# A change to a kernel

A Trainium2 kernel in raw Bass. Each change is traced through the code before it is run; then its result is given, and at the end why.

## The inputs

From the reference program:

~~~python
D_MODEL = 1024
BATCH = 1
SEQ = 1024
DEPTH = 1
CHUNK = 64
HEAD_DIM = 64
A_Q_HEADS = 8
A_KV_HEADS = 2
A_GROUP = A_Q_HEADS // A_KV_HEADS
A_WINDOW = 128
A_BAND = A_WINDOW // CHUNK
B_HEADS = 8
B_LEFT_CHUNKS = 8
B_BAND = B_LEFT_CHUNKS + 1
B_REL_CLIP = 256
T5_BUCKETS = 32
T5_MAX_DIST = 128
D_FF = 4 * D_MODEL
EPS = 1e-6
SCALE = HEAD_DIM ** -0.5
NEG = -1e30
A_Q_W = A_Q_HEADS * HEAD_DIM
A_KV_W = A_KV_HEADS * HEAD_DIM
B_W = B_HEADS * HEAD_DIM
MIX_W = A_Q_W + B_W
IN_W = A_Q_W + 2 * A_KV_W + 3 * B_W
kernel_name = "hybrid_swa_sink_chunked_relbias_block"
_drawn_inputs = setup_inputs
def setup_inputs(seed: int = 0) -> dict:
    key = jax.random.key(seed)
    ks = jax.random.split(key, 14)
    f32 = jnp.float32
    nrm = lambda k, shp, sc: jax.random.normal(k, shp, f32) * sc
    return {
        "x": nrm(ks[0], (BATCH, SEQ, D_MODEL), 1.0),
        "w_in": nrm(ks[1], (DEPTH, D_MODEL, IN_W), D_MODEL ** -0.5),
        "b_in": nrm(ks[2], (DEPTH, IN_W), 0.02),
        "w_out": nrm(ks[3], (DEPTH, MIX_W, D_MODEL), MIX_W ** -0.5),
        "sinks": nrm(ks[4], (DEPTH, A_Q_HEADS), 0.5),
        "t5_bias": nrm(ks[5], (T5_BUCKETS, A_Q_HEADS), 0.2),
        "rel_table": nrm(ks[6], (DEPTH, 2 * B_REL_CLIP + 1, B_HEADS), 0.2),
        "g_pre_mix": 1.0 + nrm(ks[7], (DEPTH, D_MODEL), 0.05),
        "g_post_mix": 1.0 + nrm(ks[8], (DEPTH, D_MODEL), 0.05),
        "g_pre_mlp": 1.0 + nrm(ks[9], (DEPTH, D_MODEL), 0.05),
        "g_post_mlp": 1.0 + nrm(ks[10], (DEPTH, D_MODEL), 0.05),
        "w_up": nrm(ks[11], (DEPTH, D_MODEL, D_FF), D_MODEL ** -0.5),
        "w_down": nrm(ks[12], (DEPTH, D_FF, D_MODEL), D_FF ** -0.5),
    }
def setup_inputs(seed=0):
    import zlib
    import numpy as np
    out = dict(_drawn_inputs(seed))
    spreads = {}
    factors = {'sinks': 8.0}
    for name, (base, spread) in spreads.items():
        noise = np.random.default_rng([zlib.crc32(name.encode()), seed]).standard_normal(out[name].shape)
        drawn = base * np.exp(spread * noise) if base else spread * noise
        out[name] = __import__('jax').numpy.asarray(drawn.astype(out[name].dtype))
    for name, factor in factors.items():
        out[name] = (out[name] * factor).astype(out[name].dtype)
    return out
~~~

## The kernel

This version passes the check below. Parts that the changes do not touch are left out, as marked.

~~~python
import math
from contextlib import ExitStack
import numpy as np
import concourse.bass as bass
from concourse import mybir
P = 128
D = 1024
SEQ = 1024
T = SEQ // P
KT = D // P
HD = 64
FF = 4 * D
# ... lines 13 to 23 left out
A_STEPS = 4 * T
# ... lines 25 to 46 left out
MADE = {cp: n + 1 for n, cp in enumerate(SEQUENCE)}
# ... lines 48 to 75 left out
def parts_made(p):
    return max(n + 1 for n, part in enumerate(PARTS) if part[0] == p)
def chunk_made(c):
    return max(MADE[c, p] for p in STEADY)
def place(n):
    if n < A_STEPS:
# ... lines 82 to 87 left out
def paired(n):
    return A_STEPS + 2 <= n < PAIRED and n % T < 4
def filled(n):
    if n < 0:
        return 0
    if n < 14:
        return -(-128 * (n + 1) // 14)
    if n < A_STEPS:
        return 128 + -(-40 * (n - 13) // 18)
    return min(168 + 4 * (n - 31), 8 * HALVES)
def halves_done(n):
    return [m for m in range(HALVES) if filled(n - 1) < 8 * (m + 1) <= filled(n)]
def step_of(triple):
    return min(n for n in range(STEPS) if filled(n) > triple)
def split_step(j):
    if j < 6:
        return (3, 11, 14, 17, 23, 32)[j]
    done = step_of(8 * (V_HALVES + 2 * (j - 1)) - 1)
    return done + 3
def chunks_of(n):
    nk = keys_of(n)
    if n < A_STEPS:
        return [(0, 4, True)] if n % 2 and n // 2 not in TURNED_A else []
    if turned_b(n):
        return [(nk, nk, True)] if nk < B_KEYS else [(nk, 4, True), (nk + 4, 1, False)]
    if nk < B_KEYS:
        return [(0, nk, True), (nk, nk, False)]
    return [(0, 4, True), (4, 4, True), (8, 2, n >= LATE - 1)]
TURNED_B = range(A_STEPS + 2, LATE - 2)
def turned_b(n):
    return n in TURNED_B
def turns_until(n):
    return min(max(n - TURNED_B[0], 0), len(TURNED_B))
def scored_first(n):
    return n % 2 == 1 and n % T > 4 and n < LATE
def fill_bank(m):
    return 4 + m % 2 if m < SINGLE else 4
EXCHANGED = (4, 5, 6, 7)
KX = KT - len(EXCHANGED)
SPLIT_WITH = ((), (1,), (2,), (3, 4), (5,), (6,), (7,), ())
def column_done(k):
    return 2 * (k + 1) if k < 2 else k + 3
def rows_squared(k):
    return sum(len(SQUARED[j]) for j in range(k))
ROW_SQUARED = [n + 1 + max(0, k - EXCHANGED[0] + 1) for k in range(KT) for n in SQUARED[k]]
def blocks_squared(k):
    return rows_squared(k) + k - EXCHANGED[0] + 1
def chunks_until(n):
    return sum(len(chunks_of(m)) for m in range(n))
def chunk_banks():
    banks, last = {}, {}
    for n in range(STEPS):
        for c in range(len(chunks_of(n))):
            if n >= LATE - 1:
                bank = (6, 4, 5)[(len(banks) + A_STEPS // 2) % 3]
            elif turned_b(n):
                bank = 5 if paired(n) and n % T == 1 else (6, 5)[c]
            else:
                bank = 6 if n < A_STEPS else (6, 5, 6)[c]
            banks[n, c] = bank, last.get(bank)
            last[bank] = n, c
    return banks
def copied(n, c):
    by_act = chunks_of(n)[c][2]
    return (0 if by_act else len(TURNED_A)) + sum(d[2] == by_act for m in range(n) for d in chunks_of(m)) + sum(d[2] == by_act for d in chunks_of(n)[:c + 1])
# ... lines 153 to 158 stand in the diff
    rel = np.arange(LA) - 255
    n = np.abs(rel)
    large = 8 + (np.log(np.maximum(n, 1).astype(np.float32) / np.float32(8)) / np.float32(math.log(16))
                 * np.float32(8)).astype(np.int32)
    b = np.where(rel > 0, 16, 0) + np.where(n < 8, n, np.minimum(large, 15))
    cuts = [0] + [j for j in range(1, LA) if b[j] != b[j - 1]] + [LA]
    return [(cuts[r], cuts[r + 1], int(b[cuts[r]])) for r in range(len(cuts) - 1)]
def build(nc, x, w_in, b_in, w_out, sinks, t5, rel, g_pre_mix, g_post_mix, g_pre_mlp, g_post_mlp,
          w_up, w_down, out):
    ctx = ExitStack()
    base = -(-nc.sbuf_base // 64) * 64
    def sb(name, kb, shape, dt=F32):
        return nc.alloc_sbuf_tensor_at(name, shape, dt, offset=base + int(kb * 1024))
    def sem(name):
        return ctx.enter_context(nc.semaphore(name))
    with ctx:
        x_hi = sb("x_hi", 0, [P, KT, SEQ], F32R)
        x_lo = sb("x_lo", 32, [P, KT, SEQ], F32R)
        v_tok = sb("v_tok", 64, [P, VW // 64, T, 64])
        q_hi, q_lo, k_hi, k_lo = ([sb(f"{n}{s}", 84 + 16 * s + 4 * i, [P, SEQ], F32R) for s in range(2)]
                                  for i, n in enumerate(("bq_hi", "bq_lo", "bk_hi", "bk_lo")))
        ak_hi = sb("ak_hi", 100, [P, SEQ], F32R)
        ak_lo = sb("ak_lo", 104, [P, SEQ], F32R)
        aq_hi, aq_lo = ([sb(f"{n}{s}", at + 4 * i, [P, SEQ], F32R) for s, at in enumerate((108, 184, 192, 138.25))]
                        for i, n in enumerate(("aq_hi", "aq_lo")))
        bias_b = sb("bias_b", 116, [P, 2, 2, B_KEYS * P])
        bias_a = [sb(f"bias_a{p // 2}", at, [P, 2, 2, 3 * 64])[:, p % 2]
                  for q, at in ((0, 122), (2, 129.0625)) for p in (q, q + 1)]
        score_a = [sb(f"score_a{n}", at, [P, 4, 3 * 64 + 1]) for n, at in enumerate((126.03125, 122))]
        prob_a = [sb(f"prob_a{n}", at, [P, 4, P]) for n, at in enumerate((132.0625, 204))]
        turn_in_a = [sb(f"turn_in_a{n}", at, [P, 4 * P]) for n, at in enumerate((108, 110))]
        probT_a = [sb(f"probT_a{n}", at, [P, 4, P]) for n, at in enumerate((134.0625, 136.0625))]
        v_odd = (sb("v_odd0", 125.03125, [P, 2, 2, 64]), sb("v_odd1", 166.25, [P, 2, 3, 64]), sb("v_odd2", 121, [P, 2, 2, 64]))
        prob_b = sb("prob_b", 126.0625, [P, 4, B_KEYS * P])
        probT_b = sb("probT_b", 136.0625, [P, 4, B_KEYS * P])
        tmp = sb("tmp", 146.25, [P, 2, 512])
        w_raw, wf_lo, wf_hi = ([sb(f"{n}{s}", 150.25 + 8 * s + at, [P, KT, P], dt) for s in range(2)]
                               for n, at, dt in (("w_raw", 0, F32), ("wf_lo", 0, F32R), ("wf_hi", 4, F32R)))
        mix = sb("mix", 168, [P, 2, T, 4, P])
        turn_in = [sb(f"turn_in{n}", at, [P, B_KEYS * P]) for n, at in enumerate((64, 204))]
        rrow = sb("rrow", 200, [P, SEQ])
        bv = sb("bv", 204, [P, VW])
        xraw = sb("xraw", 168, [P, KX, T, P])
        w1_raw = sb("w1_raw", 64, [P, KT, FIRST_TILES * P])
        w1_lo = sb("w1_lo", 64, [P, KT, FIRST_TILES * P], F32R)
        w1_hi = sb("w1_hi", 126, [P, KT, FIRST_TILES * P], F32R)
        rcols = sb("rcols", 80, [P, SEQ])
        sq = sb("sq", 150.25, [P, 2, KX, P])
        sel = sb("sel", 154.25, [P, P])
        parts = sb("parts", 154.75, [P, len(EXCHANGED), 32])
        quarters = sb("quarters", 121.5, [P, 32])
        sq_blocks = [sb(f"sq_blocks{n}", at, [P, SEQ]) for n, at in enumerate((155.25, 122, 188 if KX == 3 else 184))]
        wv_hi = [sb(f"wv_hi{k}", at, [P, VW], F32R) for k, at in enumerate((84, 86.5, 89, 91.5, 94, 96.5, 116, 118.5))]
        wv_raw, wv_lo = ([sb(f"{n}{k}", at, [P, VW], dt)
                          for k, at in enumerate((160.25, 162.75, 138.5, 141, 143.5, 192, 194.5, 197))]
                         for n, dt in (("wv_raw", F32), ("wv_lo", F32R)))
        x_blocks = {k: sb(f"x_blocks{k}", at, [P, SEQ]) for k, at in zip(EXCHANGED, (188, 92, 76, 108))}
        x_turned = {k: sb(f"x_turned{k}", at, [P, SEQ]) for k, at in zip(EXCHANGED, (192, 112, 116, 76))}
        bv_cols = sb("bv_cols", 121, [P, 32])
        bv_rows = sb("bv_rows", 121.25, [P, 32])
        relrow = sb("relrow", 100, [8, 520])
        brow = sb("brow", 102.25, [8, LB])
        t5row = sb("t5row", 105.5, [8, 32])
        arow = sb("arow", 106, [8, LA])
# ... lines 223 to 225 left out
        def unit(name, u, shape, dt=F32):
# ... lines 227 to 273 left out
        nmax, rsum, rinv = ([small[:, at + 4 * n:at + 4 * n + 4] for at in (82, 124)] for n in range(3))
# ... lines 275 to 278 left out
        ps = ctx.enter_context(nc.psum_tensor("ps", [P, 8, 512], F32))
# ... lines 280 to 288 left out
        def load_first_weights(eng, g):
            k0, k1 = ((0, 1), (1, 3), (3, KT))[g]
            eng.dma_start(w1_raw[:, k0:k1, 0:P], w_in[AK, :, k0:k1, :]).then_inc(s_w1[g], 16)
            for hh in range(2):
# ... lines 293 to 295 left out
                else:
                    for p in range(2):
                        at = P + P * p + 64 * hh
                        eng.dma_start(w1_raw[:, k0:k1, at:at + 64], w_in[2 * hh, :, k0:k1, 64 * p:64 * p + 64]
# ... lines 300 to 313 left out
        def bias_of(e):
            at = (13, 1, 3, 2, 4)[e] if e < 5 else 5 + (e - 5) // 2 + 4 * is_key(e)
            return bcol[:, at:at + 1]
# ... lines 317 to 320 left out
        def pair_operands(n):
            p = place(n)[0]
            if n < A_STEPS:
                return (*tile_buffers(1 + p), ak_hi, ak_lo)
            return (*tile_buffers(5 + 2 * (p - 4)), *tile_buffers(6 + 2 * (p - 4)))
        def score_of(n, hh):
            if n < A_STEPS:
# ... lines 328 to 340 left out
        def chunk_copy(n, c):
            first, count, by_act = chunks_of(n)[c]
            nk = keys_of(n)
            if n < A_STEPS:
# ... lines 345 to 432 left out
        s_mix = sem("mix_stored")
# ... lines 434 to 538 left out
        def _(sp):
# ... lines 540 to 599 left out
            def exchange_step(n):
# ... lines 601 to 604 left out
                if n < TURNED_B[2]:
                    sp.wait_ge(s_pv, A_STEPS)
# ... lines 607 to 674 left out
            sp.wait_ge(s_pv, A_STEPS)
            load_bias(5)
            for n in range(A_STEPS + 1, LATE):
# ... lines 678 to 916 left out
        def _(act):
# ... lines 918 to 946 left out
                        nc.scalar.activation(x_hi[:, k, cols], ps[:, 6 * k + h], ACT.Copy, scale=g1[:, k:k + 1]
                                             ).then_inc(s_xhi, 1)
                        if k == 0 and h == 0:
                            first_hi(0)
                else:
                    if k in EXCHANGED:
                        square_blocks(k)
                    act.wait_ge(s_xt, column_done(k))
                    nc.scalar.activation(x_hi[:, k], column(k), ACT.Copy, scale=g1[:, k:k + 1]).then_inc(s_xhi, 1)
                for j in SPLIT_WITH[k]:
                    first_hi(j)
                for n in SQUARED[k]:
                    square_rows(n)
                if k == KT - 1:
                    for j in range(4):
                        value_hi(j)
                    act.wait_ge(s_ss1, len(EXCHANGED) + 3)
                    nc.scalar.activation(std1, ss1, ACT.Sqrt, bias=epsc, scale=1.0 / D).then_inc(s_std1, 1)
                    act.wait_ge(s_ch1, 1 + STEP)
                    for t in range(T // 2, T):
                        last = nc.scalar.activation(rcols[:, t * P:(t + 1) * P], ones[:], ACT.Copy, scale=rs1[:, t:t + 1])
                    last.then_inc(s_rcol, 1)
            def tile_hi(i):
                e, h = half_tile(i)
                act.wait_ge(s_et, i + 1)
                if e == 0:
                    act.wait_ge(s_rowst, 32)
                elif e in USERS:
                    act.wait_ge(s_qk, USERS[e])
                nc.scalar.activation(tile_buffers(e)[0][:, h * 512:h * 512 + 512], tmp[:, i % 2], ACT.Identity,
                                     bias=bias_of(e)).then_inc(s_ehi, 1)
            value_hi(4)
            act.wait_ge(s_rowp, 1)
            nc.scalar.activation(rrow[:], two(6), ACT.Copy).then_inc(s_row, 1)
            for k in range(5, KT):
                value_hi(k)
            act.wait_ge(s_bsc, 1)
            for i in range(2 * FIRST_TILES):
                tile_hi(i)
            nc.scalar.activation(spare[:, 3:4], epsc, ACT.Exp)
            def copy_chunk(n, c):
                act.wait_ge(s_pt, chunks_until(n) + c + 1)
                if n >= 4:
                    act.wait_ge(s_pv, n - 3 if n < A_STEPS else n - 1)
                dst, src = chunk_copy(n, c)
                nc.scalar.activation(dst, src, ACT.Copy).then_inc(s_pta, 1)
            def exp(n, hh):
                act.wait_ge(s_nm, 2 * n + hh + 1)
                slot = 2 * (n % 2) + hh
                if n < A_STEPS:
                    src = dst = score_a[turn(n // 2)][:, slot, columns_of(n)[0]:]
                    act.wait_ge(s_sc, n // 2 + 1)
                elif hh == 0 and turned_b(n):
                    src, dst = key_blocks(score_of(n, 0)), quarters_first(sent_probs(n))
                    if turned_b(n - 2):
                        act.wait_ge(*exchanged(n - 2))
                else:
                    src = dst = prob_of(n, hh)[:, first_column(n):]
                if n >= 2:
                    act.wait_ge(s_ri, 2 * (n - 2) + hh + 1)
                nc.scalar.activation(dst, src, ACT.Exp, bias=nmax[turn(n // 2)][:, slot:slot + 1],
                                     scale=-1.0, accum_out=rsum[turn(n // 2)][:, slot:slot + 1]).then_inc(s_exp, 1)
            def normalize(n):
                at = 2 * (n % 2)
# ... lines 1011 to 1021 stand in the diff
                last.then_inc(s_mix, 1)
            def store_mix(g):
                act.wait_ge(s_pv, 4 * g + 4)
                t = 4 * (g % 2)
                nc.scalar.activation(mix[:, 1, t:t + 4, g // 2 - 4], blocks(ps[:, 7, :]), ACT.Copy).then_inc(s_mix, 1)
            def wo_high(k):
                act.wait_ge(s_in[k], (64 if k in EXCHANGED else 16) + (32 if k < 4 else 16))
                nc.scalar.activation(wo_hi[:, k], wo_raw[:, k], ACT.Copy).then_inc(s_wohi, 1)
            def mix_hi(pos):
                nc.scalar.activation(blocks4(mixr_hi, pos), mix[:, :, ORDER[pos]], ACT.Copy).then_inc(s_mh, 1)
            def splits(n):
                for j in range(FILL_TILES):
                    if split_step(j) == n:
                        act.wait_ge(s_win[j % 2], 32 + 16 * (j // 2))
                        nc.scalar.activation(wf_hi[j % 2][:], w_raw[j % 2][:], ACT.Copy).then_inc(s_whi0, 1)
            def tiles_hi(halves):
                for m in halves:
                    if m >= V_HALVES:
                        tile_hi(m - V_HALVES + 2 * FIRST_TILES)
            for n in range(0, 2 * T, 2):
                for m in (n, n + 1):
                    for hh in range(2):
                        exp(m, hh)
                if n and chunks_of(n - 1):
                    copy_chunk(n - 1, 0)
                if n and n % 4 == 0:
                    store_first_mix(n)
                splits(n)
                tiles_hi(halves_done(n - 1))
                tiles_hi(halves_done(n))
                splits(n + 1)
            for n in range(2 * T, A_STEPS, 4):
                tiles_hi(halves_done(n - 1))
                for m in range(n, n + 4):
                    for hh in range(2):
                        exp(m, hh)
                    if m == n + 1 and chunks_of(n - 1):
                        copy_chunk(n - 1, 0)
                store_first_mix(n)
                tiles_hi(halves_done(n))
                splits(n)
                if chunks_of(n + 1):
                    copy_chunk(n + 1, 0)
                for m in (n + 1, n + 2):
                    splits(m)
                    tiles_hi(halves_done(m))
                splits(n + 3)
            for n in range(A_STEPS, STEPS + 3):
                if n == A_STEPS + 2:
                    store_first_mix(n + 2)
                elif n % 4 == 2:
                    store_mix((n - 6) // 4)
                if A_STEPS < n < LATE and not paired(n - 1) and not scored_first(n):
                    copy_chunk(n - 1, 0)
                if n == LATE:
                    tiles_hi(halves_done(n - 1))
                if n < STEPS and not (paired(n) and n % 2):
                    for m in (n, n + 1) if paired(n) else (n,):
                        for hh in range(2):
                            exp(m, hh)
                        if scored_first(m):
                            copy_chunk(m - 1, 0)
                        if turned_b(m):
                            normalize(m)
                if n == A_STEPS:
# ... lines 1087 to 1101 left out
                if n == STEPS - 2:
                    act.wait_ge(s_mix, 16)
# ... lines 1104 to 1185 left out
            act.wait_ge(s_mix, 17)
# ... lines 1187 to 1278 left out
            for n in range(STEPS2):
# ... lines 1280 to 1286 left out
                if q == 0:
                    part = (c >= 2) + (c >= 4) + (c >= 6) + (c >= 9)
                    act.wait_ge(s_w11[part], 16 * (2, 2, 2, 3, 7)[part])
# ... lines 1290 to 1324 left out
        def _(dve):
# ... lines 1326 to 1437 left out
            def scores_a(n):
# ... lines 1439 to 1447 left out
                for hh in range(2):
# ... lines 1449 to 1451 left out
                    at = 6 + 4 * turn(r) + slot
                    nc.vector.memset(spare[:, at:at + 1], 0.0)
# ... lines 1454 to 1457 left out
            def turn_a(r):
                if r not in TURNED_A:
                    return
                m = turned_a(r)
                dve.wait_ge(s_hb[m % 2], 80 + 64 * (m // 2 + 1))
                if r >= 2:
                    dve.wait_ge(s_pv, 2 * r - 2)
                sent = turn_in_a[r % 2][:] if r in DIRECT_A else first_probs(r).rearrange("p h n -> p (h n)")
                nc.vector.transpose(probT_a[r % 2].rearrange("p h n -> p (h n)"), sent).then_inc(s_ptd, 1)
# ... lines 1467 to 1491 left out
            def scores(n):
# ... lines 1493 to 1497 left out
                if n == A_STEPS:
                    dve.wait_ge(s_p, 2 * A_STEPS)
                elif n > A_STEPS:
# ... lines 1501 to 1511 left out
            def normalize(n, hh):
                at = 2 * (n % 2) + hh
# ... lines 1514 to 1516 left out
                else:
                    dve.wait_ge(s_p, 2 * (n - 2) + hh + 1 if n < A_STEPS + 2 else probs_made(n - 2, hh))
                nc.vector.reciprocal(rinv[0][:, at:at + 1], rsum[0][:, at:at + 1]).then_inc(s_ri, 1)
# ... lines 1520 to 1524 left out
                nc.vector.tensor_scalar(prob_of(n, hh)[:, c0:c1], prob_of(n, hh)[:, c0:c1], rinv[0][:, at:at + 1],
                                        None, ALU.mult).then_inc(s_p, 1)
            def copy_chunk(n, c):
                dve.wait_ge(s_pt, chunks_until(n) + c + 1)
                if n >= 2:
                    dve.wait_ge(s_pv, n - 1)
                dst, src = chunk_copy(n, c)
                nc.vector.tensor_copy(dst, src).then_inc(s_ptd, 1)
            def turn_probs(n):
                dve.wait_ge(*exchanged(n))
                dve.wait_ge(s_pv, n - 1)
                cols = slice(0, keys_of(n) * P)
                nc.vector.transpose(prob_t(n, 0)[:, cols], turn_in[n % 2][:, cols]).then_inc(s_tb, 1)
            def copies_of(n):
                for c in range(len(chunks_of(n))):
                    if not chunks_of(n)[c][2]:
                        copy_chunk(n, c)
            def wo_low(k):
                dve.wait_ge(s_wohi, k + 1)
                nc.vector.tensor_tensor(wo_lo[:, k], wo_raw[:, k], wo_hi[:, k].bitcast(F32), ALU.subtract).then_inc(s_wolo, 1)
            def mix_lo(pos):
                dve.wait_ge(s_mh, pos + 1)
                nc.vector.tensor_tensor(blocks4(mixr_lo, pos), mix[:, :, ORDER[pos]],
                                        blocks4(mixr_hi, pos).bitcast(F32), ALU.subtract).then_inc(s_ml, 1)
            def splits(n):
                for j in range(FILL_TILES):
                    if split_step(j) == n:
                        dve.wait_ge(s_whi0, j + 1)
                        nc.vector.tensor_tensor(wf_lo[j % 2][:], w_raw[j % 2][:], wf_hi[j % 2][:].bitcast(F32), ALU.subtract
                                                ).then_inc(s_wlo0, 1)
            def take(halves):
                for m in halves:
                    if m < V_HALVES:
                        dve.wait_ge(s_fill, m + 1)
                        values(2 + m // 2, m % 2, 4 + m % 2)
                    else:
                        tile_scaled(m - V_HALVES + 2 * FIRST_TILES)
            def take_low(halves):
                for m in halves:
                    if m >= V_HALVES:
                        tile_lo(m - V_HALVES + 2 * FIRST_TILES)
            for n in range(0, 2 * T, 2):
                if n != LATE_TILE:
                    take(halves_done(n - 1))
                scores_a(n)
                scores_a(n + 1)
                if n < 12:
                    take(halves_done(n))
                if n in TURNED_FIRST:
                    turn_a(TURNED_FIRST[n])
                normalize_a(n)
                if n == LATE_TILE:
                    take(halves_done(n - 1)[:1])
                splits(n)
                if n == LATE_TILE:
                    take(halves_done(n - 1)[1:])
                take_low(halves_done(n - 1))
                if n >= 12:
                    take(halves_done(n))
                take_low(halves_done(n))
                if n in TURNED_LAST:
                    turn_a(TURNED_LAST[n])
                splits(n + 1)
            for n in range(2 * T, A_STEPS, 4):
                take(halves_done(n - 1))
                for m in range(n, n + 4):
                    scores_a(m)
# ... lines 1592 to 1597 stand in the diff
                    turn_a(n // 2 - 1)
                normalize_a(n + 2)
                take_low(halves_done(n))
                splits(n)
                for m in (n + 1, n + 2):
                    take(halves_done(m))
# ... lines 1604 to 1616 stand in the diff
                if n >= LATE or n == A_STEPS + 2:
                    copies_of(n - 1)
                if paired(n) and n % T == 2:
                    scores(n + 1)
                if n < STEPS and not (paired(n) and n % 2):
                    for hh in range(2):
                        normalize(n, hh)
                if turned_b(n - 1):
                    turn_probs(n - 1)
                if n < LATE and n != A_STEPS + 2 and not paired(n - 1):
                    copies_of(n - 1)
                if paired(n) and n % T == 0:
                    scores(n + 1)
                if paired(n) and n % 2 == 0:
                    for hh in range(2):
                        normalize(n + 1, hh)
                if paired(n) and n % 2:
                    copies_of(n - 1)
                    copies_of(n)
                if n < LATE:
                    take_low(done)
                splits(n)
                if n == STEPS - 1:
                    mix_lo(0)
                if n == STEPS:
                    for k in range(KT):
                        wo_low(k)
            def transposed(pos):
                g, j = group(pos)
                cols = slice(j * P, (j + 1) * P)
                if g == 0:
                    dve.wait_ge(s_b1hi, j + 1)
                    nc.vector.tensor_tensor(b1_lo[:, :, cols], raw[:, j % 2], b1_hi[:, :, cols].bitcast(F32), ALU.subtract
                                            ).then_inc(s_b1lo, 1)
                    return
                form_t1(pos)
                form_t2(pos)
                form_t34(pos)
            def turn_blocks(pos):
                s = pos % 2
                dve.wait_ge(s_hb[s], hb0[s] + 64 * (pos // 2 + 1))
                raws = sum(ORDER[i] < 4 for i in range(pos))
                if raws:
                    dve.wait_ge(s_raw, KT * raws)
                if pos - raws:
                    dve.wait_ge(s_b22, pos - raws)
                    dve.wait_ge(s_tt1, pos - raws)
                nc.vector.transpose(two(4), hs[:, s]).then_inc(s_t2, 1)
            def form_t1(pos):
                j = ORDER[pos] - 4
                dve.wait_ge(s_t2, pos + 1)
                dve.wait_ge(s_raw, KT * (j + 1))
                for k in range(KH):
                    last = nc.vector.scalar_tensor_tensor(
                        out=b_raw[5][:, k, j * P:(j + 1) * P], in0=turned(pos)[:, k * P:(k + 1) * P], scalar=g2[:, k:k + 1],
                        in1=raw[:, j % 2, k], op0=ALU.mult, op1=ALU.subtract)
                last.then_inc(s_tt1, 1)
            def form_t2(pos):
                j = ORDER[pos] - 4
                cols = slice(j * P, (j + 1) * P)
                dve.wait_ge(s_tt1, j + 1)
                dve.wait_ge(s_b22, j + 1)
                nc.vector.tensor_tensor(b_raw[6][:, :, cols], b_raw[3][:, :, cols], b_raw[5][:, :, cols], ALU.subtract
                                        ).then_inc(s_ts2, 1)
# ... lines 1681 to 1903 left out
            def scale_group0(half):
                t = half // 2
                if half == 0:
                    dve.wait_ge(s_gf, 16)
                dve.wait_ge(s_ssf, t + 1)
                cols = slice(half % 2 * HALF, half % 2 * HALF + HALF)
# ... lines 1910 to 1928 left out
            def normalise(b):
# ... lines 1930 to 1943 left out
                for part in (slice(HALF, D), slice(0, HALF)) if b == 3 else (slice(0, D),):
                    nc.vector.scalar_tensor_tensor(out=xf[4 + b][:, part], in0=yg[:, b, part], scalar=rs,
                                                   in1=xf[4 + b][:, part], op0=ALU.mult, op1=ALU.add).then_inc(s_olast, 1)
# ... lines 1947 to 1999 left out
        def _(pe):
# ... lines 2001 to 2076 left out
                if t == 0:
                    pe.wait_ge(s_row, 1)
                else:
                    pe.wait_ge(s_et, 2)
                for k in range(KT):
                    if t == 0:
                        pe.wait_ge(s_wvlo, k + 1)
                    for b in range(2):
                        last = value_products(t, b, 6 - 2 * t + b, k)
                last.then_inc(s_v01, 1)
            def scaled_when(m):
                return 2 * FIRST_TILES + m - V_HALVES + 1
            def fill(n):
                m, k = n // KT, n % KT
                if k == 0 and m < V_HALVES + 2:
                    pe.wait_ge(s_vst, 3 + m)
                elif k == 0:
                    pe.wait_ge(s_et, scaled_when(m - (2 if m < SINGLE else 1)))
                if m < V_HALVES:
                    last = value_products(2 + m // 2, m % 2, 4 + m % 2, k)
                else:
                    j, h = (m - V_HALVES) // 2, m % 2
                    if k == 0 and h == 0:
                        pe.wait_ge(s_wlo0, j + 1)
                    cols = slice(h * 512, h * 512 + 512)
                    last = three(ps[:, fill_bank(m), :], wf_hi[j % 2][:, k], wf_lo[j % 2][:, k], x_hi[:, k, cols], x_lo[:, k, cols],
                                 k == 0, k == KT - 1)
                if k == KT - 1:
                    last.then_inc(s_fill, 1)
            def scores_a(n):
                p, t = place(n)
                if n == 0:
                    pe.wait_ge(s_elo, 6)
                elif t == 0 and p >= 2:
                    pe.wait_ge(s_elo, (8, 10)[p - 2])
                if n >= 4 and n % 2 == 0:
                    pe.wait_ge(s_nm, 2 * n - 4)
                qh, ql, kh, kl = pair_operands(n)
                tok = slice(t * P, (t + 1) * P)
                keys = slice(max(t * P - 64, 0), (t + 1) * P)
                for i, (q, k) in enumerate(((qh, kh), (qh, kl), (ql, kh))):
                    for hh in range(2):
                        rows = slice(64 * hh, 64 * hh + 64)
                        last = pe.matmul(score_of(n, hh), q[rows, tok], k[rows, keys], start=(i == 0), stop=(i == 2))
                last.then_inc(s_qk, 1)
            def transposes_a(n):
                if n // 2 in TURNED_A:
                    return
                bank, former = CHUNK_BANKS[n + 1, 0]
                if former is not None:
                    pe.wait_ge(s_pta, copied(*former))
                pe.wait_ge(s_p, 2 * n + 4)
                for hh in range(2):
                    for i in range(2):
                        at = (2 * hh + i) * P
                        last = pe.transpose(ps[:, bank, at:at + P], first_probs(n // 2)[:, 2 * i + hh], ident[:])
                last.then_inc(s_pt, 1)
            def weigh_a(n):
                r, t = n // 2, place(n)[1]
                if r in TURNED_A:
                    pe.wait_ge(s_ptd, turned_a(r) + 1)
                else:
                    pe.wait_ge(s_pta, copies(n + 1, True))
                if r < T:
# ... lines 2141 to 2154 stand in the diff
                            probs = probT_a[r % 2].rearrange("p h n -> p (h n)").rearrange("p (c h j) -> p h c j", c=4, j=32)[
                                :, slice(hh, 4, 2), :, 16 * half:16 * half + 16]
                        last = pe.matmul(out_, values, probs, start=True, stop=True)
                last.then_inc(s_pv, 2)
            def scores(n):
                p, t = n // T, n % T
                nk = keys_of(n)
                first = (t + 1 - nk) * P
                if t == 0:
                    pe.wait_ge(s_elo, (14, 18, 22, 26)[p - 4])
                if not (paired(n) and n % 2):
                    pe.wait_ge(s_nm, 2 * n)
                    if turned_b(n - 1):
                        pe.wait_ge(s_exp, 2 * n - 1)
                qh, ql, kh, kl = pair_operands(n)
                tok = slice(t * P, (t + 1) * P)
                parts = 2 if nk * P > 512 else 1
                width = nk * P // parts
                for c in range(parts):
                    keys = slice(first + c * width, first + (c + 1) * width)
                    for i, (q, k) in enumerate(((qh, kh), (qh, kl), (ql, kh))):
                        for hh in range(2):
                            rows = slice(64 * hh, 64 * hh + 64)
                            last = pe.matmul(score_of(n, hh)[:, c * width:(c + 1) * width], q[rows, tok], k[rows, keys],
                                             start=(i == 0), stop=(i == 2))
                last.then_inc(s_qk, 1)
            def transposes(n, c):
                start, count, by_act = chunks_of(n)[c]
                nk = keys_of(n)
                bank, former = CHUNK_BANKS[n, c]
                c0 = first_column(n)
                if former is None:
                    if bank == 4:
                        pe.wait_ge(s_et, 2 * (FIRST_TILES + FILL_TILES))
                    elif bank == 5:
                        pe.wait_ge(s_et, scaled_when(SINGLE - 2))
                else:
                    pe.wait_ge(s_pta if chunks_of(former[0])[former[1]][2] else s_ptd, copied(*former))
                pe.wait_ge(s_p, probs_made(n, (start + count - 1) // nk))
                for i in range(count):
                    hh, k = (start + i) // nk, (start + i) % nk
                    last = pe.transpose(ps[:, bank, i * P:(i + 1) * P], prob_of(n, hh)[:, c0 + k * P:c0 + (k + 1) * P], ident[:])
                last.then_inc(s_pt, 1)
            def weigh(n):
                p, t = n // T, n % T
                nk = keys_of(n)
                pe.wait_ge(s_pta, copies(n, True))
                if copies(n, False):
                    pe.wait_ge(s_ptd, copies(n, False))
                if turned_b(n):
                    pe.wait_ge(s_tb, tb0 + turns_until(n + 1))
                if n % 4 == 0:
                    pe.wait_ge(s_mix, n // 4 + 1)
                for k in range(nk):
                    for hh in range(2):
                        out_ = ps[64 * hh:64 * hh + 64, 7, (t % 4) * P:(t % 4) * P + P]
                        if hh == 0 and turned_b(n):
                            out_ = out_.rearrange("p (j c) -> p c j", c=4)
                        last = pe.matmul(out_, v_tok[:, 2 + 2 * (p - 4) + hh, t + 1 - nk + k],
                                         weighed_probs(n, hh, k), start=(k == 0), stop=(k == nk - 1))
                last.then_inc(s_pv, 1)
            def first_out(k):
                pe.wait_ge(s_wohi, k + 1)
                for blk in range(2):
                    pe.matmul(ps[:, blk, :], mixr_hi[:, 1, k], wo_hi[:, k, blk * 512:blk * 512 + 512],
                              start=(k == 0), stop=False)
# ... lines 2221 to 2230 stand in the diff
                        transposes_a(n - 2)
                    if m == first + (14 if n < 12 else 7):
                        transposes_a(n)
                    fill(m)
            for n in range(A_STEPS, STEPS + 1):
                first, end = min(filled(n - 1), 8 * HALVES), filled(min(n, STEPS - 1))
                if n < STEPS and not (paired(n) and n % 2):
                    scores(n)
                if paired(n) and n % 2 == 0:
                    scores(n + 1)
                if A_STEPS + 2 < n < LATE and n % 2:
# ... lines 2242 to 2256 stand in the diff
                    if n % T == 1:
                        transposes(n, 0)
                elif not paired(n - 1):
                    for c in range(min(2, len(chunks_of(n - 1)))):
                        transposes(n - 1, c)
                for m in range(first, end):
                    if m == first + 3 and n % T == 3:
                        transposes(n, 0)
                    elif m == first + 2 and len(chunks_of(n - 1)) == 3:
                        transposes(n - 1, 2)
                    fill(m)
                if first + 2 >= end and len(chunks_of(n - 1)) == 3:
                    transposes(n - 1, 2)
                if n >= LATE:
                    weigh(n - 2)
                if n == STEPS - 1:
                    pe.wait_ge(s_nm, 2 * STEPS)
                    pe.wait_ge(s_mh, 1)
                    first_out(0)
                    first_out(1)
            first_out(2)
            weigh(STEPS - 1)
            pe.wait_ge(s_ml, 1)
            for k in range(KT):
                pe.wait_ge(s_wolo, k + 1)
                for blk in range(2):
                    cols = slice(blk * 512, blk * 512 + 512)
                    if k < 3:
                        pe.matmul(ps[:, blk, :], mixr_hi[:, 1, k], wo_lo[:, k, cols], start=False, stop=False)
                        pe.matmul(ps[:, blk, :], mixr_lo[:, 1, k], wo_hi[:, k, cols], start=False, stop=False)
                    else:
                        last = three(ps[:, blk, :], mixr_hi[:, 1, k], mixr_lo[:, 1, k], wo_hi[:, k, cols], wo_lo[:, k, cols],
                                     False, k == KT - 1)
            last.then_inc(s_y, 1)
            def out_tile(pos):
                s = pos % 2
                pe.wait_ge(s_mh, pos + 1)
                pe.wait_ge(s_ml, pos + 1)
                if pos >= 2:
                    pe.wait_ge(s_yn, pos - 1)
                for blk in range(2):
                    cols = slice(blk * 512, blk * 512 + 512)
                    for k in range(KT):
                        last = three(ps[:, 2 * s + blk, :], mixr_hi[:, 1 - s, k], mixr_lo[:, 1 - s, k],
                                     wo_hi[:, k, cols], wo_lo[:, k, cols], k == 0, k == KT - 1)
                last.then_inc(s_y, 1)
            def out_tile_low(pos):
                s = pos % 2
                pe.wait_ge(s_mh, pos + 1)
                pe.wait_ge(s_yn, pos - 1)
                for blk in range(2):
                    for k in range(KT):
                        last = pe.matmul(ps[:, 2 * s + blk, :], mixr_hi[:, 1 - s, k],
                                         wo_lo[:, k, blk * 512:blk * 512 + 512], start=(k == 0), stop=False)
                return last
            def out_tile_high(pos):
                s = pos % 2
                pe.wait_ge(s_ml, pos + 1)
                for blk in range(2):
                    if blk and pos == T - 1:
                        last.then_inc(s_yh, 1)
                    for k in range(KT):
                        cols = slice(blk * 512, blk * 512 + 512)
                        pe.matmul(ps[:, 2 * s + blk, :], mixr_hi[:, 1 - s, k], wo_hi[:, k, cols],
# ... lines 2321 to 2346 left out
            def product(c, p, between=None):
                s = c % 2
                pe.wait_ge(s_wlo[s], weights_at(c, p))
                at = MADE[c, p] - 1
                if FORMER[at] is not None:
                    done, by = SEQUENCE[FORMER[at]]
# ... lines 2353 to 2400 left out
            def half_step(n, half, bank, first, final):
                r = ring_slot(n)
                tok = slice(3 * P, 4 * P)
                cols = slice(half * 256, half * 256 + 256)
# ... lines 2405 to 2477 left out
~~~

## The check

Each version is built for the chip and then run in the instruction-level simulator with its race detector on. The run must end, and the outputs must be finite and agree with the reference within bounds. A version can fail by a data race, a semaphore race, a deadlock, NaN or inf, wrong values, a read of memory that it has not written, or a refusal by the build. The simulator fills memory that was never written with NaN and refuses most reads of bytes that still belong to an earlier tile. The race detector takes semaphore waits and drains, with what follows from them, as order. Queue order serves between TensorE's matmuls and transposes, except in the row-tile case below; on another engine it does not order a compute instruction's write after an earlier compute instruction's read, whatever the distance. It also counts as data races, when nothing orders them, two engines on one PSUM bank and 32-partition quadrant, reads included; two matmuls from different row tiles of one tiling mode into one bank and quadrant; and two Pool instructions in which different Q7 cores both read or both write the same 16 partitions, the cores being counted from each operand's start partition. A wait on an engine's compute instruction covers its earlier compute instructions. Most reads of SBUF or PSUM bytes last written under another tensor's name are refused, padding included.

## Change 1, to the kernel above

~~~diff
--- before.py
+++ after.py
@@ -153,6 +153,14 @@
 def copies(n, by_act):
     return (0 if by_act else len(TURNED_A)) + sum(c[2] == by_act for m in range(n + 1) for c in chunks_of(m))
 CHUNK_BANKS = chunk_banks()
+def rounds_weighed(n):
+    if n <= 2 * T:
+        return [r for r in (n // 2 - 3, n // 2 - 2) if r >= 0]
+    if n == 2 * T + 4:
+        return [T - 1]
+    return [n // 2 - 4, n // 2 - 3]
+def weighed_half(r):
+    return (r + 1) % 2 if r < T else r % 2
 def turned_a(r):
     return sum(m < r for m in TURNED_A)
 def t5_runs():
@@ -1011,11 +1019,11 @@
                 act.wait_ge(s_ri, 2 * n + 1)
                 nc.scalar.activation(sent_probs(n), sent_probs(n), ACT.Copy, scale=rinv[0][:, at:at + 1]).then_inc(s_pb, 1)
             def store_first_mix(n):
-                rounds = [r for r in (n // 2 - 3, n // 2 - 2) if 0 <= r < 2 * T]
+                rounds = rounds_weighed(n)
                 act.wait_ge(s_pv, 2 * rounds[-1] + 2)
                 both = rounds[0] // T == rounds[-1] // T
                 for part in (rounds,) if both else ([r] for r in rounds):
-                    p, t, at = 2 * (part[0] // T), part[0] % T, (part[0] + 1) % 2 * 256
+                    p, t, at = 2 * (part[0] // T), part[0] % T, 256 * weighed_half(part[0])
                     last = nc.scalar.activation(
                         mix[:, 0, t:t + len(part), p:p + 2],
                         ps[:, 7, at:at + 256 * len(part)].rearrange("p (q k n) -> p q k n", q=len(part), k=2), ACT.Copy)
@@ -1592,6 +1600,8 @@
                 take_low(halves_done(n - 1))
                 if n == 2 * T:
                     turn_a(T - 1)
+                else:
+                    turn_a(n // 2 - 2)
                 normalize_a(n)
                 take(halves_done(n))
                 if n > 2 * T:
@@ -1604,13 +1614,13 @@
                     splits(m)
                     take_low(halves_done(m))
                 splits(n + 3)
-                turn_a(n // 2)
             for n in range(A_STEPS, STEPS + 1):
                 done = halves_done(n - 1)
                 take(done)
                 if n < STEPS and not (paired(n) and n % 2):
                     scores(n)
                 if n == A_STEPS:
+                    turn_a(2 * T - 2)
                     turn_a(2 * T - 1)
                 if n == LATE:
                     take_low(done)
@@ -2141,14 +2151,14 @@
                     pe.wait_ge(s_vst, 2 * t + 2)
                     if t:
                         pe.wait_ge(s_tab, 32 if t < 3 else 64 if t < 6 else 96)
-                if r % 2:
-                    pe.wait_ge(s_mix, (r + 1) // 2)
+                if r % 2 == (r < T):
+                    pe.wait_ge(s_mix, (r + 1) // 2 if r < T else r // 2 + 1)
                 for half in range(2):
                     for hh in range(2):
                         heads = slice(hh, 4, 2) if r in TURNED_A else slice(2 * hh, 2 * hh + 2)
                         cols = slice(64 * hh, 64 * hh + 64)
                         values = odd_values(t)[:, hh] if t and half == 0 else v_tok[:, hh, t]
-                        out_ = ps[cols, 7, :].rearrange("p (q i n) -> p q i n", q=2, i=2)[:, (r + 1) % 2, :, 64 * half:64 * half + 64]
+                        out_ = ps[cols, 7, :].rearrange("p (q i n) -> p q i n", q=2, i=2)[:, weighed_half(r), :, 64 * half:64 * half + 64]
                         probs = probT_a[r % 2][:, heads, 64 * half:64 * half + 64]
                         if r in DIRECT_A:
                             out_ = out_.rearrange("p i (j c) -> p i c j", c=4)
@@ -2221,10 +2231,9 @@
             for n in range(0, A_STEPS, 4):
                 for m in range(n, n + 4):
                     scores_a(m)
-                if n >= 8:
-                    weigh_a(n - 6)
                 if n >= 4:
-                    weigh_a(n - 4)
+                    for r in rounds_weighed(n):
+                        weigh_a(2 * r)
                 first, end = filled(n - 1), filled(n + 3)
                 for m in range(first, end):
                     if n and m == first + 2:
@@ -2242,15 +2251,16 @@
                     weigh(n - 3)
                     weigh(n - 2)
                 if n == A_STEPS:
-                    weigh_a(n - 6)
-                    weigh_a(n - 4)
+                    for r in rounds_weighed(n):
+                        weigh_a(2 * r)
                     for m in range(first, end):
                         if m == first + 3:
                             transposes_a(n - 2)
                         fill(m)
                     continue
                 if n == A_STEPS + 1:
-                    weigh_a(n - 3)
+                    for r in rounds_weighed(n + 3):
+                        weigh_a(2 * r)
                 if paired(n) and n % 2:
                     for c in range(len(chunks_of(n - 1))):
                         transposes(n - 1, c)
~~~

### Trace

1. Hunks in order.
 - Helpers: `rounds_weighed(n)` and `weighed_half(r)` are added. They choose the round batches and the 256-column half of PSUM bank 7.
 - ACT `store_first_mix`: the rounds come from `rounds_weighed`, and the column start from `weighed_half`. It touches bank 7, `mix`, `s_pv` and `s_mix`.
 - DVE loop from 2T: `turn_a(n // 2 - 2)` is added for n above 16, before `normalize_a(n)`. It touches `probT_a`, `s_hb`, `s_pv` and `s_ptd`.
 - DVE: `turn_a(n // 2)` at the end of the iteration is removed, and `turn_a(2 * T - 2)` is added at n = 32 after `scores(32)`.
 - PE `weigh_a`: the `s_mix` condition, its count and the output half change.
 - PE loops: the code that picks the weighing batches at n = 4..28, 32 and 33 changes.

2. Is every round weighed once? T = 8 and A_STEPS = 32. `rounds_weighed` gives 4: [0], 8: [1,2], 12: [3,4], 16: [5,6], 20: [7], 24: [8,9], 28: [10,11], 32: [12,13], and 33+3 = 36: [14,15]. All of 0..15 appear once, in order, so `s_pv` still equals 2r+2 after round r. Before the change, 14 was weighed at n = 32 and only 15 at n = 33.

3. Do the bank 7 halves match between writer and reader? `weighed_half` gives 1,0,1,0,1,0,1,0 for r = 0..7, then 0,1,0,1,... for 8..15. The store at 20 takes [7] from column 0. The store at 24 takes [8,9] from column 0 with q = 2, so half 0 is round 8 and half 1 is round 9. The store at 36 takes [14,15] from column 0, with t = 6 and p = 2. At 8, [1,2] starts at half 0. All agree.

4. Does each overwrite of bank 7 wait for its store? The new condition `r % 2 == (r < T)` holds for r = 1,3,5,7 with counts 1,2,3,4, and for r = 8,10,12,14 with counts 5,6,7,8. Stores at 4,8,...,28 make `s_mix` 1..7. Round 8 waits for 5, the store of round 7 alone. Round 10 waits for 6, the store of [8,9]. The second round of each pair follows in the PE queue, and the next store waits for `s_pv` of the later round, so ACT reads while PE does not write. The call at n = 32 is in lines left out. With it the count is 8 and the call at 36 makes 9, which `weigh(32)` asks for as `n // 4 + 1` = 9. This part closes.

5. Can the moved turns deadlock? At DVE n = 20, `turn_a(8)` needs `s_pv` 14 (round 6, PE n = 16), and `turn_a(9)` needs 16 (round 7, PE n = 20). At n = 24, `turn_a(10)` needs 18. PE weighs 8 after `scores_a(24..27)`, whose highest wait is `s_nm` 48, which DVE n = 20 supplies. Round 8 also needs `s_mix` 5, from ACT n = 20, whose store waits for `s_pv` 16. At n = 28, `turn_a(12)` needs 22 and `turn_a(13)` needs 24; PE n = 28 gives both. At n = 32, `turn_a(14)` needs 26 and `turn_a(15)` needs 28; PE weighs 12 and 13 at n = 32. No cycle appears in the printed lines. A non-turned even round at n = 20, 24 or 28 would need `copy_chunk(n + 1, 0)` with `s_pv` n-2, which PE now supplies only in its next batch. The membership of `TURNED_A` is left out, so that is not decided here.

6. Does the turn order keep `s_ptd` counts? The order is still 7,8,9,...,15. Within an iteration n/2-2 comes before `normalize_a(n)`, and n/2-1 before `normalize_a(n + 2)`, so the probability buffer of a parity is turned before its next normalization is issued. This closes as issue order; the waits inside `normalize_a` are left out.

7. Which bytes do the late round 14 operations hold? Round 14 uses `probT_a[0]`, at 134.0625 KiB, [P,4,128] fp32 = 2 KiB, up to 136.0625. `prob_b` starts at 126.0625 and spans four rows of 640 fp32 = 2.5 KiB each. The rows start at 126.0625, 128.5625, 131.0625 and 133.5625, and end at 136.0625. Row 3 therefore covers all of `probT_a[0]`. By the slot rule `2 * (n % 2) + hh`, used in `exp` and `normalize`, rows 2 and 3 belong to odd steps, so step 33 is their first user.

8. Does step 33 really reach those bytes? It has t = 1, so two key blocks, 256 columns, 1 KiB. `first_column` is left out. If it starts at column 0, row 3 is written at 133.5625..134.5625, which overlaps from 134.0625. If it is right-aligned at column 384, the write is 135.0625..136.0625, wholly inside. Either placement hits `probT_a[0]`. Steps 32's rows end at 131.0625 and do not.

9. What kept them apart before? The old PE order was: n = 32, `scores(32)`, weigh 13, weigh 14; then n = 33, `scores(33)` with `last.then_inc(s_qk, 1)`. DVE must have step 33's `s_qk` before it takes those scores. A wait on an engine's compute instruction covers its earlier compute instructions, so that wait covered round 14's reads of `probT_a[0]`. It also covered `turn_a(14)`, through weigh 14's `s_ptd` wait. Round 15, weighed after `scores(33)`, reads `probT_a[1]` from 136.0625, exactly where `prob_b` ends.

10. What is the order now? PE n = 33 issues `scores(33)` first, then `for r in rounds_weighed(n + 3): weigh_a(2 * r)`, which are rounds 14 and 15. Step 33's `s_qk` no longer covers weigh 14. DVE may write `prob_b` row 3 while the round 14 matmuls read `probT_a[0]`. Weigh 14 moreover waits for `s_mix` 8, a store that can come late, so the window is real.

11. Does another wait close it? DVE `turn_a(15)` waits for `s_pv` 28, only round 13. `take(halves_done(32))` concerns fills issued before PE n = 33. The body under `elif n > A_STEPS:` in `scores` is left out; the printed sibling branch waits on `s_p`, which no `weigh_a` raises. `load_bias(5)` waits for `s_pv` 32 but serves pair 5, not step 33. ACT's `exp(33)` also writes row 3 in place, with waits on `s_nm` and `s_ri` only. No printed line demands `s_pv` 30 before the write.

12. The same shift may leave a DVE pair open, unless a left-out wait covers it: `turn_a(14)` writes `probT_a[0]`, and `scores(33)` later writes over it on the same engine. The Trainium skill's VectorE page warns that the DRAIN between ops is not a data fence for a dependent access, and queue order does not serve in the check. The former cover through weigh 14 is gone here too.

13. Is `probT_b`, at 136.0625, safe against round 15? The ACT copy for step 32 waits for `s_pv` n-1 = 31, met only at 32, after round 15. That closes.

14. Weighing: counts, halves and stores are consistent, and the deadlock routes visible in print close, save the unseen membership of `TURNED_A`. The fault met first is the write of `prob_b` row 3 for step 33 against round 14's matmul reads of `probT_a[0]`, with the DVE write pair possibly beside it. An unseen `s_pv` wait in `scores` could be a rescue. The forecast is a data race.

Verdict before the run: it fails with a data race (chance of passing: 20 in 100).

### Result

The version failed with a data race.

~~~text
RaceCondition: Single-core race (core 0)
WRITE(prob_b_86) without proper synchronization with prior op READ(probT_a0_81) which is PE instruction #1068, but this WRITE is only synchronized with PE instructions through #1067.
Prior Instruction I-8360 :  PE Matmult wait:S[mix_stored]>=8 out=[dt.float32@ps_set+3584:[[4096, 64], [128, 2], [1, 4], [4, 16]]] in=[dt.float32@probT_a0_81_set:[[512, 128], [64, 2], [128, 4], [1, 16]], dt.float32@v_odd2_85_set:[[256, 128], [1, 64]]] start_tensor_calc=True stop_tensor_calc=True tile_size=(128, 64) tile_position=(0, 0) 
Current Instruction I-4582 : DVE TENSOR_TENSOR_REDUCE_ADD_MIN out=[dt.float32@prob_b_86_set+2304:[[2560, 128], [1, 256]], dt.float32@small_343_set+85:[[160, 128], [1, 1]]] in=[dt.float32@ps_set+1024:[[4096, 128], [1, 256]], dt.float32@bias_b_70_set+1024:[[2560, 128], [1, 256]], 300000000000000000000000000000000000000, 1] isa_opcode=174 verify=True op_name=TENSOR_TENSOR_REDUCE_ADD_MIN rd1_en=True subdim=0 shape=CustomDveShape.TTSS imm2=0.0 row=1 perf_max=0 stateful=False 
~~~

## Trying a fix

Steps 7 to 11 found it: PE #1068, waiting for `mix_stored` 8, is round 14 reading `probT_a0`; DVE writes `prob_b` from element 2304, row 3 column 384, for step 33. That write needs `s_pv` 30; waiting there keeps the new batch [14, 15].

~~~diff
--- before.py
+++ after.py
@@ -1504,4 +1504,6 @@
                 if t == 0:
                     dve.wait_ge(s_bm, p + 1)
+                if n == A_STEPS + 1:
+                    dve.wait_ge(s_pv, A_STEPS - 2)
                 if n == A_STEPS:
                     dve.wait_ge(s_p, 2 * A_STEPS)
~~~

`s_pv` reaches 30 only after round 14, which also waited for `turn_a(14)`, so both the read and the earlier DVE write are covered. Round 14 needs turns issued at DVE step 32 and the store giving `s_mix` 8, likely in ACT step 32, so no cycle appears. The remaining risk is a left-out reuse of other round 14 operands, or a later fault hidden by this one; a pass is likely. Chance of passing: 82 in 100.

The patched version passed the check.

The run confirms that waiting for `s_pv` 30 closes the race and shows no deadlock; the patched version was not run on a chip. It cures the fault and keeps the batch [14, 15], but gives up overlap of step 33's DVE score work with round 14. Weighing round 14 ahead of `scores(33)` on PE, as before the change, should also serve. The forecast guessed from left-out lines that the eighth store is in ACT step 32.

## Why change 1 failed

The rule comes from the check: a semaphore wait on an engine's compute instruction covers its earlier compute instructions, not later ones. Before the change, `weigh_a(n - 4)` at step 32 put round 14 ahead of `scores(33)`, so the wait for `s_qk` protected its reads. The change puts round 14 behind `scores(33)`, where that wait no longer covers it. A chip would be at risk too: the Trainium skill's architecture page says engines run in parallel and unsynced access to the same memory is a real hazard.

The trace in hindsight. Steps 7 to 10 decided it and hold. The message's offset confirms step 8's right-aligned case. Step 12's page citation went beyond its support: the cited DRAIN warning concerns read-after-write, and whether a left-out wait covered its DVE write pair stayed open. The message does not name it, and the patched version restores the cover through round 14. Steps 4, 5, 6, 8, 9 and 11 leaned on left-out lines. The failing run settles step 11: no unseen `s_pv` wait guarded the write. The patched version, with the same turns and batches, shows no deadlock in the simulator.

To carry over. When a consumer is moved later on its queue past an instruction whose semaphore another engine waits on, list the buffers it reads or writes, including those that share bytes under another name, and check whether that wait was what protected them.
